# A change to a kernel

A Trainium2 kernel in raw Bass. Each change is traced through the code before it is run; then its result is given, and at the end why.

## The inputs

From the reference program:

~~~python
D_MODEL = 2048
BATCH = 1
SEQ = 256
DEPTH = 1
CHUNK = 64
Q_BLOCK = 128
HEAD_DIM = 128
D_MIX = D_MODEL
D_SB = D_MIX // 2
D_CH = D_MIX - D_SB
N_HEADS_SB = D_SB // HEAD_DIM
N_HEADS_CH = D_CH // HEAD_DIM
LEFT_CHUNKS = 8
BAND = LEFT_CHUNKS + 1
REL_CLIP = 256
N_REL = REL_CLIP + CHUNK
D_IN = 4 * D_SB + 4 * D_CH
NORM_EPS = 1e-6
NEG_BIG = -1e30
MLA_NOPE = 128
MLA_ROPE = 64
MLA_V = 128
MLA_HEADS = D_MODEL // MLA_V
MLA_Q_RANK = 768
MLA_KV_RANK = 512
MLA_QK = MLA_NOPE + MLA_ROPE
ROPE_THETA = 10000.0
SWA_HEAD_DIM = 64
SWA_HEADS = D_MODEL // SWA_HEAD_DIM
SWA_KV_HEADS = 4
SWA_GROUP = SWA_HEADS // SWA_KV_HEADS
WINDOW = 128
BLOCK = 128
REL_BUCKETS = 32
REL_MAX_DIST = 128
D_FF = 5632
CONV_WIDTH = 3
EPS = 1e-6
NEG = -1e30
MLA_IN = MLA_Q_RANK + MLA_KV_RANK + MLA_ROPE
SWA_Q = SWA_HEADS * SWA_HEAD_DIM
SWA_KV = SWA_KV_HEADS * SWA_HEAD_DIM
N_BRANCH = 2
IN_COLS = MLA_IN + SWA_Q + 2 * SWA_KV + N_BRANCH * D_MODEL
_drawn_inputs = setup_inputs
def setup_inputs(seed=0):
    out = dict(first_inputs(seed))
    for name, value in second_inputs(seed + 1).items():
        if name != "x":
            out[name + "_2"] = value
    return out
def setup_inputs(seed=0):
    import zlib
    import numpy as np
    out = dict(_drawn_inputs(seed))
    spreads = {}
    factors = {'norm_g': 6.122,
     'q_norm_g': 8.0,
     'k_norm_g': 8.0,
     'rel_bias': 8.0,
     'g_q_lat_2': 50.392,
     'g_kv_lat_2': 23.096,
     'sinks_2': 56.128,
     'conv_b_2': 200.0,
     'c_2': 3.509,
     'w_ada_2': 3.298,
     'b_ada_2': 8.0,
     'g_pre_mix_2': 8.0,
     'g_post_mix_2': 8.0,
     'w_in_2': 4.818,
     'w_uq_2': 5.144,
     'w_ukv_2': 4.839,
     'rel_bias_2': 44.38,
     'w_o_2': 4.82,
     'g_pre_ffn_2': 8.0,
     'g_post_ffn_2': 8.0,
     'w_up_2': 4.689,
     'conv_w_2': 4.679,
     'w_down_2': 4.686}
    for name, (base, spread) in spreads.items():
        noise = np.random.default_rng([zlib.crc32(name.encode()), seed]).standard_normal(out[name].shape)
        drawn = base * np.exp(spread * noise) if base else spread * noise
        out[name] = __import__('jax').numpy.asarray(drawn.astype(out[name].dtype))
    for name, factor in factors.items():
        out[name] = (out[name] * factor).astype(out[name].dtype)
    return out
~~~

## The kernel

This version passes the check below. Parts that the changes do not touch are left out, as marked.

~~~python
from contextlib import ExitStack, contextmanager
import numpy as np
import concourse.bass as bass
from concourse import mybir
F32 = mybir.dt.float32
F32R = mybir.dt.float32r
BF16 = mybir.dt.bfloat16
ALU = mybir.AluOpType
ACT = mybir.ActivationFunctionType
AX = mybir.AxisListType
ds = bass.ds
P = 128
SEQ = 256
ST = SEQ // P
D = 2048
KT = D // P
PANEL = 512
SLOTS = KT // 2
AHEAD = 3
RING = 4
EPS = 1e-6
NEG = -1e30
HD = 128
N_A = N_B = 8
CHUNK = 64
REL_CLIP = 256
N_REL = REL_CLIP + CHUNK
MLA_H, ROPE, Q_RANK, KV_RANK = 16, 64, 768, 512
# ... lines 29 to 32 left out
FF = 5632
FT = FF // P
# ... lines 35 to 37 left out
C_ADA, C_CONVB, C_CONVW = 128, 256, 384
PARAM_ROWS = [108, 96, FT * 2, FT * 2, FT * 2, FT * 2]
SH1, SC1, GT1, SH2, SC2, GT2 = range(6)
class Tally:
    def __init__(self, eng, credits):
        self.eng, self.credits = eng, credits
# ... lines 44 to 47 left out
        if self.i is not None and key in self.stride:
# ... lines 49 to 52 left out
    def ready(self, sem, k=1):
        return self._next(("ready", sem.name), k) + self.credits.get(sem.name, 0)
    def free(self, sem, k=1):
        return self._next(("free", sem.name), k)
    def skip(self, sem, k=1, what="ready"):
        self._next((what, sem.name), k)
    @contextmanager
    def loop(self, n, **strides):
        keys = {}
        for name, k in strides.items():
            what, sem = name.split("_", 1)
            keys[(what, sem)] = k
        before = dict(self.count)
        with self.eng.Fori(0, n) as i:
            self.i, self.stride = i, keys
            yield i
            self.i = None
        for key in {*self.count, *keys}:
            moved = self.count.get(key, 0) - before.get(key, 0)
            if moved != keys.get(key, 0):
                raise ValueError(f"{key}: moved {moved}, stride {keys.get(key, 0)}")
            self.count[key] = before.get(key, 0) + n * moved
def block_kernel(nc, x, norm_g, w_in, q_norm_g, k_norm_g, rel_bias, w_out, c_2, w_ada_2, b_ada_2,
# ... lines 76 to 79 left out
    with ctx:
# ... lines 81 to 83 left out
        credits = {"chunk_used": RING, "acc_free0": 1, "acc_free1": 1,
# ... lines 85 to 89 left out
        def sem(name):
            s = ctx.enter_context(nc.semaphore(name))
            semaphores[name] = s
            return s
        raw = sb("raw", [P, RING, 1024])
        w_hi = sb("w_hi", [P, RING, 1024], F32R)
        w_lo = sb("w_lo", [P, RING, 1024], F32R)
        aT_hi = sb("aT_hi", [P, KT, SEQ], F32R)
        aT_lo = sb("aT_lo", [P, KT, SEQ], F32R)
# ... lines 99 to 101 left out
        arena = sb("arena", [P, 19584])
        def rows(at, width):
            return arena[:, at:at + ST * width].rearrange("p (s n) -> p s n", s=ST)
        X = rows(0, D)
        QKV_B = rows(0, 3 * N_B * HD)
        QKV_A = rows(6144, 3 * N_A * HD)
        ADA_1 = arena[:, 12288:12288 + 2 * D]
        ADA_SC2 = arena[:, 16384:16384 + D]
        PARAM = arena[:, 16384:16384 + 768].rearrange("p (t n) -> p t n", t=6)
        Q = rows(0, MLA_H * (HD + ROPE))
        KV = rows(6144, MLA_H * 2 * HD)
        LATR = rows(6144, LAT)
        QS = rows(14336, SWA_H * SWA_D)
        KVS = rows(18432, 2 * SWA_G * SWA_D)
        KR = rows(19456, ROPE)
        MIX = rows(4096, D)
        G_MIX = arena[:, 8192:8192 + D]
# ... lines 119 to 124 stand in the diff
        ADA_GT2 = arena[:, 17408:17408 + D]
        stage = sb("stage", [P, ST, 2, HD])
        qkT = sb("qkT", [P, 2 * SEQ])
        s_sb = sb("s_sb", [P, 2, 384])
        pT = sb("pT", [P, 2, 384])
        bias = sb("bias", [P, 1024])
# ... lines 131 to 145 left out
        stat = sb("stat", [P, 16])
# ... lines 147 to 152 left out
        squares = sb("squares", [P, 4 * ST])
# ... lines 154 to 156 left out
        PS = ctx.enter_context(nc.psum_tensor("PS", [P, 8, 512], F32))
        B_T, B_S0, B_S1, B_P, B_O = 2, 3, 4, 5, 7
        B_G = 6
        B_UP1 = 4
# ... lines 161 to 164 left out
        conv_g = [s_sb[:, 0, 0:SEQ], pT[:, 0, 0:SEQ]]
        conv_u = [s_sb[:, 1, 0:SEQ], pT[:, 1, 0:SEQ]]
# ... lines 167 to 170 left out
        landed = [sem(f"landed{i}") for i in range(RING)]
        hi_ready, lo_ready = sem("hi_ready"), sem("lo_ready")
        chunk_used = sem("chunk_used")
# ... lines 174 to 178 left out
        ada_done = sem("ada_done")
# ... lines 180 to 183 left out
        stored = sem("stored")
# ... lines 185 to 189 left out
        var_ready, std_ready = sem("var_ready"), sem("std_ready")
# ... lines 191 to 201 left out
        sb_w_done, sb_o_ready, sb_o_done = sem("sb_w_done"), sem("sb_o_ready"), sem("sb_o_done")
        ada_cols, mod_ready = sem("ada_cols"), sem("mod_ready")
        win_cols, win_ready, win_stored = sem("win_cols"), sem("win_ready"), sem("win_stored")
        x_saved = sem("x_saved")
        kr_staged, kr_T, kr_ready = sem("kr_staged"), sem("kr_T"), sem("kr_ready")
        acc_zeroed, row_landed, ffn_row_landed = sem("acc_zeroed"), sem("row_landed"), sem("ffn_row_landed")
# ... lines 208 to 215 stand in the diff
        block = ctx.enter_context(nc.Block())
        PE_PANEL = dict(ready_lo_ready=8, free_acc_free0=1, free_acc_free1=1)
        LANDED = {f"ready_landed{r}": 16 for r in range(RING)}
        ACT_PANEL = dict(**{k: 2 * v for k, v in LANDED.items()}, free_chunk_used=8)
        DVE_PANEL = dict(ready_hi_ready=8)
        START_B = (1, 3)
        COLUMNS = ((0, 1), (2, 3), (4,), (5,), (6,), (7,), (), ())
        def due(slot, after, start, before):
            j, odd = divmod(slot - after, 2)
            who = start if j >= 0 else before
            return None if odd or who is None else (*who, j % 4)
        N_PANELS = 16 + 4 + 3 + 1 + 6 + 8 + 4 + 4 + 4 + 4
        @block.sync
        def _(sp):
            T = Tally(sp, credits)
            n_raw, n_ada, n_bias = [0], [0], [0]
            def load(src, first=False):
                m = n_raw[0]
                n_raw[0] += 1
                if not first:
                    sp.wait_ge(lo_ready, T.ready(lo_ready))
# ... lines 237 to 239 left out
                sp.dma_start(dst, src).then_inc(landed[m % RING], 16)
            def load_chunk(w, j, c0, first=False):
                load(w[2 * P * j:2 * P * (j + 1), ds(c0, PANEL)].rearrange("(k p) n -> p k n", p=P), first)
            def load_ada(row, c0):
                j = n_ada[0] % 2
                n_ada[0] += 1
                sp.wait_ge(ada_done, T.free(ada_done))
                sp.dma_start(ada_raw[:, j, :], w_ada_2[0, ds(row, P), c0:c0 + 1024]).then_inc(ada_landed[j], 16)
# ... lines 248 to 266 left out
            for s in range(ST):
                sp.dma_start(X[:, s, :], x[0, s * P:(s + 1) * P, :]).then_inc(x_landed, 16)
            for j in range(2):
                load_chunk(W_IN, j, 4 * N_A * HD, first=True)
            for t, r, src, n in [(0, C_NORM, norm_g, KT), (0, C_PREMIX, g_pre_mix_2, KT),
# ... lines 272 to 275 left out
                sp.dma_start(PARAM[r:r + n, t, :], src.rearrange("a (r n) -> (a r) n", n=P)).then_inc(par_landed, 16)
            sp.dma_start(PARAM[0:2 * FT, 3:6, :], conv_w_2[0].rearrange("t (r n) -> r t n", n=P)).then_inc(par_landed, 16)
# ... lines 278 to 280 left out
            sp.dma_start(sink[:], bass.AP(sinks_2.tensor, 0, [[0, P], [1, SWA_H]])).then_inc(misc_landed, 16)
            sp.dma_start(hot, bucket_hot).then_inc(misc_landed, 16)
            sp.wait_ge(const_ready, 1)
            sp.dma_start(table[0:BUCKETS, :], rel_bias_2).then_inc(misc_landed, 16)
# ... lines 285 to 289 left out
            def chunk_bias(h):
                b = n_bias[0] % 2
                n_bias[0] += 1
                sp.wait_ge(bias_used, T.free(bias_used))
                for q0 in (0, CHUNK):
                    first, end = 2 * P * b + CHUNK - q0, 2 * P * (b + 1)
                    src = bass.AP(rel_bias.tensor, h * N_REL, [[1, CHUNK], [1, end - first]])
                    sp.dma_start(bias[q0:q0 + CHUNK, first:end], src).then_inc(bias_landed[b], 16)
# ... lines 298 to 334 left out
            def window_bias(i, slot):
# ... lines 336 to 340 left out
                sp.wait_ge(bias_used, T.free(bias_used))
# ... lines 342 to 344 left out
            sp.wait_ge(win_stored, 16)
            sp.wait_ge(s_read, T.ready(s_read, N_B + MLA_H))
# ... lines 347 to 352 left out
            def load_down(kt, half):
                load(w_down_2[0, ds(kt * P, P), 1024 * half:1024 * (half + 1)])
            panels(4, W_O, 0, lambda j: load_up(j, 0), ada_piece(SH2, 8), free_ada_done=4)
            def up_panel(p, kt=None, last=False):
                for slot in range(SLOTS):
                    if slot + RING < SLOTS:
                        load_up(slot + RING, p * 256)
                    elif last:
                        load_down(slot // 2 - 2, slot % 2)
                    else:
                        load_up(slot + RING - SLOTS, p * 256 + 256)
                    if kt is not None and slot in (1, 5):
                        load_ada(kt * P, GT2 * D + 1024 * (slot // 4))
            up_panel(0)
            with T.loop(KT, ready_lo_ready=8, free_ada_done=2) as i:
                up_panel(i + 1, i)
            with T.loop(4, ready_lo_ready=8) as i:
                up_panel(i + (KT + 1))
            up_panel(21, last=True)
            with T.loop(FT // 2 - 1, ready_lo_ready=4) as i:
# ... lines 373 to 386 stand in the diff
            def select(dst, keep_if, base, channel, step, fill):
                return nc.gpsimd.affine_select(out=dst, in_=dst, compare_op=keep_if, fill=fill, base=base,
                                               pattern=[[step, dst.shape[1]]], channel_multiplier=channel)
            for k, (dst, v) in enumerate(((ident, 0.0), (ident_b, 0.0), (tri, -1.0), (below, 1.0), (neg_b, NEG),
                                          (ones, 1.0), (minus1, -1.0), (zero_c, 0.0))):
                nc.gpsimd.memset(dst[:], v).then_inc(pool_step, 1)
# ... lines 393 to 407 left out
            def stage_sb(h):
                pool.wait_ge(sb_transposed, T.free(sb_transposed))
# ... lines 410 to 412 left out
            pool.wait_ge(acc_free[1], credits["acc_free1"] + 9)
            pool.wait_ge(qk_transposed, credits["qk_transposed"] + N_B)
# ... lines 415 to 418 left out
            for s in range(ST):
                nc.gpsimd.dma_start(X[:, s, :], x[0, s * P:(s + 1) * P, :]).then_inc(x_again, 16)
            pool.wait_ge(s_read, credits["s_read"] + N_B)
# ... lines 422 to 425 left out
            def rope(dst, src, done):
                half = ROPE // 2
                nc.gpsimd.tensor_tensor(tmp_r[:, :, 0:half], src[:, :, half:ROPE], sinT[:, :, 0:half], ALU.mult)
                nc.gpsimd.tensor_tensor(tmp_r[:, :, half:ROPE], src[:, :, 0:half], sinT[:, :, half:ROPE], ALU.mult)
                nc.gpsimd.tensor_tensor(dst, src, cosT, ALU.mult).then_inc(pool_step, 1)
                pool.wait_ge(pool_step, T.ready(pool_step))
                nc.gpsimd.tensor_tensor(dst, dst, tmp_r, ALU.add).then_inc(done, 1)
# ... lines 433 to 438 left out
            for s in range(ST):
                nc.gpsimd.dma_start(x1_dram[s * P:(s + 1) * P, :], X[:, s, :]).then_inc(x_saved, 16)
            pool.wait_ge(rope_landed, 32)
            pool.wait_ge(acc_free[1], credits["acc_free1"] + 16 + 4 + 3)
            rope(stage_r, KR[:], kr_staged)
            pool.wait_ge(kr_T, 1)
            def stage_mla(h):
                pool.wait_ge(qk_transposed, T.free(qk_transposed))
# ... lines 447 to 449 left out
            pool.wait_ge(acc_free[1], credits["acc_free1"] + 16 + 4 + 4 + 6 + 1)
# ... lines 451 to 454 left out
            pool.wait_ge(o_ready, credits["o_ready"] + N_B + MLA_H // 2)
            nc.gpsimd.memset(ADA_GT1, 0.0).then_inc(acc_zeroed, 1)
            def stage_swa(group, j):
                pool.wait_ge(qk_transposed, T.free(qk_transposed))
# ... lines 459 to 464 left out
            pool.wait_ge(acc_free[1], credits["acc_free1"] + 16 + 4 + 4 + 6 + 8 + 1)
# ... lines 466 to 468 left out
            pool.wait_ge(o_ready, credits["o_ready"] + N_B + MLA_H)
# ... lines 470 to 472 left out
            pool.wait_ge(gates_used, credits["gates_used"] + 4 + 4 + 4)
            nc.gpsimd.dma_start(B_MIX, bass.AP(b_ada_2.tensor, GT1 * D, [[0, P], [1, D]])).then_inc(row_landed, 16)
            for s in range(ST):
                nc.gpsimd.dma_start(X[:, s, :], x1_dram[s * P:(s + 1) * P, :]).then_inc(x_again, 16)
            pool.wait_ge(rows_T, 8 + 8 + 8 + 5 + 8)
            nc.gpsimd.memset(ADA_GT2, 0.0).then_inc(acc_zeroed, 1)
            pool.wait_ge(acc_zeroed, 6)
# ... lines 480 to 490 stand in the diff
            n = [0]
            def split():
                m = n[0]
                n[0] += 1
                act.wait_ge(landed[m % RING], T.ready(landed[m % RING], 16))
                act.wait_ge(chunk_used, T.free(chunk_used))
                nc.scalar.activation(w_hi[:, m % RING, :], raw[:, m % RING, :], ACT.Copy).then_inc(hi_ready, 1)
            give(act, "qkT_full", "pT_full", "sb_qkT", "sb_w_done")
            nc.scalar.preload_act_table_set("natural_log_exp_and_others")
            def square(src, total):
                width = src.shape[-1]
                dst = full[:, 0:width] if width <= PANEL else \
                    PS[:, B_T:B_T + 4, :].rearrange("p b n -> p (b n)")[:, 0:width]
                nc.scalar.activation(dst, src, ACT.Square, accum_out=total).then_inc(act_step, 1)
                act.wait_ge(act_step, T.ready(act_step))
            def root(at, n=ST):
                act.wait_ge(std_ready, T.ready(std_ready))
                r = stat[:, 8 + at:8 + at + n]
                nc.scalar.activation(r, stat[:, at:at + n], ACT.Ln).then_inc(act_step, 1)
                act.wait_ge(act_step, T.ready(act_step))
                nc.scalar.activation(r, r, ACT.Exp, scale=-0.5).then_inc(var_ready, 1)
            def columns_hi(j, dst, gain=None, shift=None, banks=B_T):
                act.wait_ge(rows_T, T.ready(rows_T))
                bank = PS[:, banks + j % 4, :]
# ... lines 515 to 527 left out
            def after_T(kind, j=0):
                act.wait_ge(qk_transposed, T.ready(qk_transposed))
                act.wait_ge(scores_done, T.free(scores_done))
# ... lines 531 to 539 left out
            def after_S(kind, i=None, j=None):
                act.wait_ge(nm_full, T.ready(nm_full))
                act.wait_ge(p_transposed, T.free(p_transposed))
# ... lines 543 to 545 left out
                for e in range(n):
# ... lines 547 to 549 left out
                    for t, (a, b) in enumerate(((0, P), (P, 384))):
                        last = nc.scalar.activation(s_sb[:, e, a:b], s_sb[:, e, a:b], ACT.Exp,
                                                    bias=smx[:, 4 + n * t + e:5 + n * t + e],
                                                    accum_out=smx[:, 8 + n * t + e:9 + n * t + e])
                last.then_inc(p_done, 1)
            def after_P(kind):
                act.wait_ge(p_transposed, T.ready(p_transposed))
                act.wait_ge(o_ready, T.free(o_ready))
# ... lines 558 to 560 left out
            def squares_b(p):
                for s in range(ST):
                    act.wait_ge(acc_free[s], T.ready(acc_free[s]))
                    for j in range(PANEL // HD):
                        nc.scalar.activation(full[:, 0:HD], QKV_B[:, s, ds(p * PANEL + j * HD, HD)], ACT.Square,
                                             accum_out=mean_b[:, s, ds(p * (PANEL // HD) + j, 1)]).then_inc(act_step, 1)
                        act.wait_ge(act_step, T.ready(act_step))
            def sb_T():
                act.wait_ge(sb_transposed, T.ready(sb_transposed))
                act.wait_ge(sb_zdone, T.free(sb_zdone))
# ... lines 571 to 684 left out
            act.nop().then_inc(var_ready, 1)
# ... lines 686 to 701 left out
            for slot in range(SLOTS):
                split()
                if slot == 0:
# ... lines 705 to 708 left out
                    act.nop().then_inc(var_ready, 1)
# ... lines 710 to 715 left out
            nc.scalar.activation(krT, PS[0:ROPE, B_O, 0:SEQ], ACT.Copy).then_inc(kr_ready, 1)
            act.wait_ge(x_saved, 32)
            for c in range(3):
                for _ in range(QT):
                    split()
                for half in range(2):
                    for s in range(ST):
                        products(s if half else 0, QT)
                        nc.scalar.activation(Q[:, s, 1024 * c + PANEL * half:1024 * c + PANEL * (half + 1)],
                                             PS[:, 2 * half + s, :], ACT.Copy).then_inc(acc_free[s], 1)
# ... lines 726 to 744 left out
            def mix_squares(p):
                for s in range(ST):
                    products(s)
                    square(PS[:, s, :], squares[:, ds(p + 4 * s, 1)])
                    act.nop().then_inc(gate_ready, 1)
            first_panel(aT_hi)
            nc.scalar.preload_act_table_set("natural_log_exp_and_others")
            mix_squares(0)
            with T.loop(3, **GATED, ready_act_step=2) as i:
                for slot in range(SLOTS):
                    split()
                mix_squares(i + 1)
            act.nop().then_inc(var_ready, 1)
            root(0)
            for j in range(2 * ST):
                s, half = j // 2, j % 2
                act.wait_ge(x2_ready, j + 1)
                square(X[:, s, 1024 * half:1024 * (half + 1)], squares[:, 2 * s + half:2 * s + half + 1])
# ... lines 763 to 773 stand in the diff
                last.then_inc(conv_a, 1)
# ... lines 775 to 816 stand in the diff
            T = Tally(dve, credits)
            n = [0]
            def split():
                m = n[0]
                n[0] += 1
                dve.wait_ge(hi_ready, T.ready(hi_ready))
                nc.vector.tensor_tensor(w_lo[:, m % RING, :], raw[:, m % RING, :], w_hi[:, m % RING, :].bitcast(F32),
                                        ALU.subtract).then_inc(lo_ready, 1)
            def link(ins):
                ins.then_inc(dve_step, 1)
                dve.wait_ge(dve_step, T.ready(dve_step))
            give(dve, "acc_free0", "acc_free1", "ada_done", "s_read", "o_done", "bias_used", "conv_d", "y_done", "gates_used",
                 "sb_o_done")
            def products(s, chunks=SLOTS):
                if s == 0:
                    dve.wait_ge(acc_ready, T.ready(acc_ready))
                else:
                    dve.wait_ge(chunk_used, T.ready(chunk_used, chunks))
# ... lines 835 to 853 left out
            def ada(acc, half, kt):
# ... lines 855 to 858 left out
                dve.wait_ge(ada_done, T.ready(ada_done, 0))
                nc.vector.scalar_tensor_tensor(out=part, in0=ada_raw[:, j, :], scalar=silu_c[:, ds(kt, 1)],
                                               in1=part, op0=ALU.mult, op1=ALU.add).then_inc(ada_done, 1)
                T.skip(ada_done)
            n_ada = [0]
            def mod_columns(parts, more=False):
                dve.wait_ge(ada_cols, T.ready(ada_cols))
                for j, part in enumerate(parts):
                    base = mod[:, part, :] if more else col[:, C_ADA + KT * part:C_ADA + KT * (part + 1)]
# ... lines 868 to 870 left out
            def gain(j, g, part):
                dve.wait_ge(mod_ready, T.ready(mod_ready, 0))
                nc.vector.scalar_tensor_tensor(out=gains[:, j, :], in0=mod[:, part, :], scalar=1.0,
                                               in1=col[:, g:g + KT], op0=ALU.add, op1=ALU.mult).then_inc(mod_ready, 1)
                dve.wait_ge(mod_ready, T.ready(mod_ready))
            def mean(at, widths, parts=1):
                dve.wait_ge(var_ready, T.ready(var_ready))
# ... lines 878 to 889 left out
            def inverse_rms(at, n=ST):
                dve.wait_ge(var_ready, T.ready(var_ready))
                newton(stat[:, 8 + at:8 + at + n], stat[:, at:at + n], smx[:, 0:n])
# ... lines 893 to 897 left out
            def columns_lo(j, dst, hi, gain=None, shift=None, banks=B_T):
                dve.wait_ge(aT_hi_ready, T.ready(aT_hi_ready))
                bank = PS[:, banks + j % 4, :]
# ... lines 901 to 908 left out
                if gain is not None:
# ... lines 910 to 914 left out
                    bank = full
# ... lines 916 to 1191 left out
            dve.wait_ge(gates_used, credits["gates_used"] + 4 + 4 + 4)
            nc.vector.nop().then_inc(rows_ready, 2)
            def o_slot(slot):
                ada_piece(ADA_SH2[1], 0, slot, 8)
                if slot in (3, 6):
                    half = slot // 6
                    cols = slice(1024 * half, 1024 * (half + 1))
                    dve.wait_ge(spread_done, half + 1)
                    dve.wait_ge(row_landed, 32)
                    nc.vector.tensor_tensor(B_MIX[:, cols], PS[:, B_G:B_G + 2, :].rearrange("p b n -> p (b n)"),
                                            B_MIX[:, cols], ALU.add).then_inc(g_read, 1)
                    dve.wait_ge(g_read, half + 1)
                    link(nc.vector.tensor_tensor(G_MIX[:, cols], B_MIX[:, cols], G_MIX[:, cols], ALU.mult))
            def o_out(i):
                for s in range(ST):
                    gated(s, squares=True)
                    nc.vector.tensor_tensor(MIX[:, s, ds(i * PANEL, PANEL)], PS[:, s, :], G_MIX[:, ds(i * PANEL, PANEL)],
                                            ALU.mult).then_inc(acc_free[s], 1)
            dve.wait_ge(acc_zeroed, 5)
            first_panel(o_slot, aT_lo, aT_hi)
            o_out(0)
            with T.loop(3, **OUTP, ready_gate_ready=2) as i:
                for slot in range(SLOTS):
                    split()
# ... lines 1216 to 1218 left out
            inverse_rms(0)
            for s in range(ST):
                dve.wait_ge(acc_free[s], 1 + N_PANELS)
            dve.wait_ge(x_again, 64)
            for j in range(2 * ST):
                s, cols = j // 2, slice(1024 * (j % 2), 1024 * (j % 2 + 1))
                nc.vector.scalar_tensor_tensor(out=X[:, s, cols], in0=MIX[:, s, cols], scalar=stat[:, 8 + s:9 + s],
                                               in1=X[:, s, cols], op0=ALU.mult, op1=ALU.add).then_inc(x2_ready, 1)
            mod_columns((SH2,), more=True)
# ... lines 1228 to 1237 stand in the diff
                            op0=ALU.mult, op1=ALU.add)
                    if tap:
                        link(last)
                last.then_inc(conv_d, 1)
            def product(pair, b):
# ... lines 1243 to 1249 stand in the diff
                        taps(before + (slot - 1), slot - 1, (0 if odd else B_UP1) + slot - 1)
                    if slot in (4, 5):
# ... lines 1252 to 1257 stand in the diff
            UP = dict(ready_hi_ready=16, ready_conv_a=4, ready_dve_step=4, ready_conv_s=4)
            with T.loop(8, **UP, ready_ada_landed0=32, ready_ada_landed1=32, ready_ada_done=4) as i:
                up_panel(i * 4, True, i * 2)
                up_panel(i * 4 + 2, False, i * 2 + 1)
# ... lines 1262 to 1302 stand in the diff
            n = [0]
            give(pe, "chunk_used", "qk_transposed", "scores_done", "p_transposed", "o_ready", "sb_transposed",
                 "sb_zdone", "sb_cum", "sb_o_ready")
            def three(dst, a_hi, a_lo, w_h, w_l, first, last, weights_first=False):
                if weights_first:
                    passes = ((w_h, a_hi), (w_h, a_lo), (w_l, a_hi))
                else:
                    passes = ((a_hi, w_h), (a_hi, w_l), (a_lo, w_h))
                for j, (l, r) in enumerate(passes):
                    mm = pe.matmul(dst, l, r, start=first and j == 0, stop=last and j == 2)
                return mm
            def chunk(slot, kts, a_hi=None, a_lo=None, width=PANEL, k0=0):
                a_hi, a_lo = a_hi or aT_hi, a_lo or aT_lo
                m = n[0] % RING
                n[0] += 1
                pe.wait_ge(lo_ready, T.ready(lo_ready))
                wh = w_hi[:, m, :].rearrange("p (k n) -> p k n", k=2)
                wl = w_lo[:, m, :].rearrange("p (k n) -> p k n", k=2)
                for s in range(ST):
                    if slot == 0:
                        pe.wait_ge(acc_free[s], T.free(acc_free[s]))
                    for k in range(2):
                        kt = 2 * slot + k
                        mm = three(PS[:, s, 0:width], a_hi[:, k0 + kt, s * P:(s + 1) * P], a_lo[:, k0 + kt, s * P:(s + 1) * P],
                                   wh[:, k, 0:width], wl[:, k, 0:width], kt == 0, kt == kts - 1)
                    if slot == kts // 2 - 1 and s == 0:
                        mm.then_inc(acc_ready, 1)
                mm.then_inc(chunk_used, 1)
# ... lines 1331 to 1340 left out
            def first_panel(src, scale=None, banks=B_T, step=None, need=lambda slot: slot + 1):
                step = step or (lambda slot: chunk(slot, KT))
                pe.wait_ge(rows_ready, T.ready(rows_ready, 2))
                base = T.ready(aT_ready, 8) - 8
                for j in range(4):
                    transpose_group(j, src, scale, banks)
                for slot in range(SLOTS):
                    pe.wait_ge(aT_ready, base + need(slot))
# ... lines 1349 to 1351 left out
            def spread(acc, bank, parts):
                for b, part in enumerate(parts):
                    mm = pe.matmul(PS[:, bank + b, :], ones[:], acc[:, PANEL * part:PANEL * (part + 1)], start=True,
                                   stop=True)
                mm.then_inc(spread_done, 1)
            def ada_reduce(acc, parts=1):
                for k in range(parts * KT):
                    mm = pe.matmul(PS[:, B_O, k:k + 1], acc[:, P * k:P * (k + 1)], ones[:, 0:1], start=True, stop=True)
                mm.then_inc(ada_cols, 1)
            def head_T(kind, j=0):
                pe.wait_ge(stage_full, T.ready(stage_full))
                pe.wait_ge(qkT_full, T.free(qkT_full))
# ... lines 1364 to 1370 left out
            def head_S(kind):
                pe.wait_ge(qkT_full, T.ready(qkT_full))
                pe.wait_ge(s_read, T.free(s_read))
                for e in range(2 if kind == "swa" else 1):
                    p0, p1 = (SWA_D * e, SWA_D * (e + 1)) if kind == "swa" else (0, P)
                    for t in range(ST):
                        dst = PS[:, B_S0 + e, P * t:P * t + P * (t + 1)]
                        mm = pe.matmul(dst, qkT[p0:p1, P * t:P * (t + 1)], qkT[p0:p1, SEQ:SEQ + P * (t + 1)],
                                       start=True, stop=kind != "mla")
                        if kind == "mla":
                            mm = pe.matmul(dst, qrT[:, P * t:P * (t + 1)], krT[:, 0:P * (t + 1)], start=False, stop=True)
# ... lines 1382 to 1389 left out
            def head_O(kind, v, heads=1, w=HD):
                pe.wait_ge(pT_full, T.ready(pT_full))
                pe.wait_ge(o_done, T.free(o_done))
                for e in range(heads):
# ... lines 1394 to 1396 left out
                    mm = pe.matmul(dst, pT[:, e, 2 * P:3 * P], v(1), start=False, stop=True)
# ... lines 1398 to 1490 left out
            base = T.ready(aT_ready, 5) - 5
# ... lines 1492 to 1505 left out
            pe.wait_ge(ada_done, credits["ada_done"] + 64 + 32)
            pe.wait_ge(mod_ready, 1)
            ada_reduce(ADA_SC2)
            for c in range(3):
                for kt in range(QT):
                    m = n[0] % RING
                    n[0] += 1
                    pe.wait_ge(lo_ready, T.ready(lo_ready))
                    for half in range(2):
                        for s in range(ST):
                            if kt == 0 and half == 0:
                                pe.wait_ge(acc_free[s], T.free(acc_free[s], 2 if c else 1))
                            cols = slice(PANEL * half, PANEL * (half + 1))
                            mm = three(PS[:, 2 * half + s, :], latT_hi[:, kt, s * P:(s + 1) * P],
                                       latT_lo[:, kt, s * P:(s + 1) * P], w_hi[:, m, cols], w_lo[:, m, cols],
                                       kt == 0, kt == QT - 1)
                            if kt == QT - 1 and (half, s) != (1, 1):
                                mm.then_inc(acc_ready, 1)
                    mm.then_inc(chunk_used, 1)
            for s in range(ST):
                T.skip(acc_free[s], 1, "free")
            pe.wait_ge(ada_done, credits["ada_done"] + 64 + 32 + 16)
# ... lines 1528 to 1544 left out
            def o_step(slot):
                chunk(slot, KT)
                if slot in (2, 5):
                    if slot == 2:
                        pe.wait_ge(ada_done, credits["ada_done"] + 64 + 32 + 16 + 32)
# ... lines 1550 to 1556 left out
            pe.wait_ge(ada_done, credits["ada_done"] + 64 + 96)
            ada_reduce(ADA_SH2[1])
            def up_chunk(slot, odd):
                m = n[0] % RING
                n[0] += 1
                pe.wait_ge(lo_ready, T.ready(lo_ready))
                wh = w_hi[:, m, :].rearrange("p (k n) -> p k n", k=4)
                wl = w_lo[:, m, :].rearrange("p (k n) -> p k n", k=4)
                for e in range(2):
                    if slot == 0:
                        pe.wait_ge(conv_d, T.free(conv_d))
                    for k in range(4):
                        kt = 4 * (slot // 2) + k
                        mm = three(PS[:, (B_UP1 if odd else 0) + 2 * (slot % 2) + e, 0:SEQ], aT_hi[:, kt, :], aT_lo[:, kt, :],
                                   wh[:, k, P * e:P * (e + 1)], wl[:, k, P * e:P * (e + 1)],
                                   kt == 0, kt == KT - 1, weights_first=True)
                mm.then_inc(chunk_used, 1)
            pe.wait_ge(acc_free[0], 1 + N_PANELS)
            pe.wait_ge(acc_free[1], 1 + N_PANELS)
            first_panel(lambda s, k: X[:, s, P * k:P * (k + 1)], lambda k: 0, B_UP1, lambda slot: up_chunk(slot, False),
                        lambda slot: 2 * (slot // 2) + 2)
            with T.loop(10, ready_lo_ready=16, free_conv_d=4) as i:
                for odd in (True, False):
                    for slot in range(SLOTS):
# ... lines 1581 to 1614 stand in the diff
        "rope_cos", "rope_sin", "bucket_hot"]
def rope_tables():
    inv = (np.float32(10000.0) ** (-np.arange(0, ROPE, 2, dtype=np.float32) / np.float32(ROPE))).astype(np.float32)
    angle = np.arange(SEQ, dtype=np.float32)[:, None] * inv[None, :]
    cos, sin = np.cos(angle).astype(np.float32), np.sin(angle).astype(np.float32)
    return np.concatenate([cos, cos], 1), np.concatenate([-sin, sin], 1)
# ... lines 1621 to 1647 left out
~~~

## The check

Each version is built for the chip and then run in the instruction-level simulator with its race detector on. The run must end, and the outputs must be finite and agree with the reference within bounds. A version can fail by a data race, a semaphore race, a deadlock, NaN or inf, wrong values, a read of memory that it has not written, or a refusal by the build. The simulator fills memory that was never written with NaN and refuses most reads of bytes that still belong to an earlier tile.

## Change 1, to the kernel above

~~~diff
--- before.py
+++ after.py
@@ -119,6 +119,7 @@
         G_FFN = arena[:, 4096:4096 + D]
         H_FFN = rows(6144, D)
         YT = arena[:, 6144:6144 + FT * SEQ].rearrange("p (f t) -> p f t", f=FT)
+        JUNK = arena[:, 10240:10240 + 8 * PANEL].rearrange("p (b n) -> p b n", b=8)
         B_MIX = arena[:, 4096:4096 + D]
         ADA_GT1 = arena[:, 6144:6144 + D]
         ADA_SH2 = [arena[:, at:at + D] for at in (14336, 10240)]
@@ -208,8 +209,8 @@
         spread_done, g_read, g_copied = sem("spread_done"), sem("g_read"), sem("g_copied")
         conv_a, conv_d, conv_s, y_done = sem("conv_a"), sem("conv_d"), sem("conv_s"), sem("y_done")
         y_hi, y_ready = sem("y_hi"), sem("y_ready")
-        down_done, y_scaled, fin_ready, last_ready = (
-            sem("down_done"), sem("y_scaled"), sem("fin_ready"), sem("last_ready"))
+        down_done, bank_squared, h_ready, fin_ready = (
+            sem("down_done"), sem("bank_squared"), sem("h_ready"), sem("fin_ready"))
         def give(eng, *names):
             for name in names:
                 eng.nop().then_inc(semaphores[name], credits[name])
@@ -373,14 +374,11 @@
                 for j in range(2):
                     for half in range(2):
                         load_down(i * 2 + (2 + j), half)
-            for j in range(2 * ST):
-                s, cols = j // 2, slice(1024 * (j % 2), 1024 * (j % 2 + 1))
-                if j < 2 * ST - 1:
-                    sp.wait_ge(fin_ready, j + 1)
-                else:
-                    sp.wait_ge(last_ready, 1)
+            for j in range(4 * ST):
+                s, cols = j // 4, slice(PANEL * (j % 4), PANEL * (j % 4 + 1))
+                sp.wait_ge(fin_ready, j + 1)
                 sp.dma_start(out[0, s * P:(s + 1) * P, cols], X[:, s, cols]).then_inc(stored, 16)
-            sp.wait_ge(stored, 16 * 2 * ST)
+            sp.wait_ge(stored, 16 * 4 * ST)
         @block.gpsimd
         def _(pool):
             T = Tally(pool, credits)
@@ -480,11 +478,6 @@
             nc.gpsimd.dma_start(ADA_GT2[0:1, :], b_ada_2[:, GT2 * D:(GT2 + 1) * D]).then_inc(ffn_row_landed, 16)
             pool.wait_ge(rows_ready, 12)
             nc.gpsimd.dma_start(G_FFN, bass.AP(g_post_ffn_2.tensor, 0, [[0, P], [1, D]])).then_inc(ffn_row_landed, 16)
-            for j in range(2 * ST - 1):
-                cols = slice(1024 * (j % 2), 1024 * (j % 2 + 1))
-                pool.wait_ge(y_scaled, j + 1)
-                nc.gpsimd.tensor_tensor(X[:, j // 2, cols], X[:, j // 2, cols], H_FFN[:, j // 2, cols], ALU.add)\
-                    .then_inc(fin_ready, 1)
         @block.scalar
         def _(act):
             T = Tally(act, credits)
@@ -763,11 +756,13 @@
             act.nop().then_inc(var_ready, 1)
             root(2)
             act.wait_ge(mod_ready, T.ready(mod_ready, 4))
-            def taps(pair, b, bank):
-                if b == 0:
+            def taps(pair, b, bank, parts=(0, 1)):
+                if b == 0 and len(parts) == 2:
                     act.wait_ge(chunk_used, T.ready(chunk_used, SLOTS))
-                act.wait_ge(y_done, T.free(y_done))
-                for k, (dst, tile) in enumerate(((conv_g[b], pair), (conv_u[b], pair + FT))):
+                if 0 in parts:
+                    act.wait_ge(y_done, T.free(y_done))
+                for k in parts:
+                    dst, tile = ((conv_g[b], pair), (conv_u[b], pair + FT))[k]
                     last = nc.scalar.activation(dst, PS[:, bank + 2 * k, 0:SEQ], ACT.Identity,
                                                 bias=col[:, ds(tile + C_CONVB, 1)],
                                                 scale=col[:, ds(tile + (C_CONVW + 2 * P), 1)])
@@ -775,42 +770,55 @@
             def silu(b):
                 act.wait_ge(conv_d, T.ready(conv_d))
                 nc.scalar.activation(conv_g[b], conv_g[b], ACT.Silu).then_inc(conv_s, 1)
-            def up_panel(before, odd):
+            def y_split(kt, slot):
+                nc.scalar.activation(aT_hi[:, slot, :], YT[:, ds(kt, 1), :].rearrange("p a t -> p (a t)"),
+                                     ACT.Copy).then_inc(y_hi, 1)
+            def up_panel(before, odd, last=False):
                 for slot in range(SLOTS):
                     split()
                     if slot < 2:
                         taps(before + slot, slot, (0 if odd else B_UP1) + slot)
                     if slot in (3, 4):
                         silu(slot - 3)
+                        if last:
+                            y_split(slot - 3, slot - 3)
+                    if last and slot == 6:
+                        act.wait_ge(spread_done, 3)
+                        nc.scalar.activation(ADA_GT2, PS[:, 0:4, :].rearrange("p b n -> p (b n)"), ACT.Copy)\
+                            .then_inc(g_copied, 1)
+                    if last and slot == 7:
+                        for b in range(2):
+                            taps(42 + b, b, B_UP1 + b, (0,))
             first_panel(aT_hi, lambda k: gains[:, 1, k:k + 1], lambda k: mod[:, SH2, k:k + 1], banks=B_UP1)
             with T.loop(10, **{k: 4 * v for k, v in LANDED.items()}, free_chunk_used=16,
                         ready_chunk_used=16, free_y_done=4, ready_conv_d=4) as i:
                 up_panel(i * 4, True)
                 up_panel(i * 4 + 2, False)
-            up_panel(40, True)
-            for b in range(2):
-                taps(42 + b, b, B_UP1 + b)
-            act.wait_ge(spread_done, 3)
-            nc.scalar.activation(ADA_GT2, PS[:, 0:4, :].rearrange("p b n -> p (b n)"), ACT.Copy).then_inc(g_copied, 1)
+            up_panel(40, True, last=True)
             for b in range(2):
                 silu(b)
-            def y_split(kt, slot):
-                nc.scalar.activation(aT_hi[:, slot, :], YT[:, ds(kt, 1), :].rearrange("p a t -> p (a t)"),
-                                     ACT.Copy).then_inc(y_hi, 1)
-            y_split(0, 0)
+            act.wait_ge(chunk_used, T.ready(chunk_used, SLOTS))
+            for b in range(2):
+                taps(42 + b, b, B_UP1 + b, (1,))
+            split()
+            split()
+            split()
+            y_split(2, 0)
+            split()
             act.wait_ge(y_done, credits["y_done"] + FT)
-            with T.loop(FT // 2 - 1, **LANDED, free_chunk_used=4) as i:
+            with T.loop(FT // 2 - 2, **LANDED, free_chunk_used=4) as i:
                 for j in range(2):
                     split()
-                    y_split(i * 2 + (j + 1), (j + 1) % 2)
+                    y_split(i * 2 + (j + 3), (j + 1) % 2)
                     split()
             split()
             y_split(FT - 1, 1)
             nc.scalar.preload_act_table_set("natural_log_exp_and_others")
             for s in range(ST):
-                act.wait_ge(down_done, s + 1)
-                nc.scalar.activation(H_FFN[:, s, :], PS[:, 4 * s:4 * s + 4, :].rearrange("p b n -> p (b n)"),
-                                     ACT.Square, accum_out=stat[:, s:s + 1]).then_inc(var_ready, 1)
+                for b in range(4):
+                    act.wait_ge(down_done, 4 * s + b + 1)
+                    nc.scalar.activation(JUNK[:, 4 * s + b, :], PS[:, 4 * s + b, :], ACT.Square,
+                                         accum_out=squares[:, 4 * s + b:4 * s + b + 1]).then_inc(bank_squared, 1)
                 root(s, 1)
         @block.vector
         def _(dve):
@@ -1228,10 +1236,11 @@
             mean(2, [D], 2)
             inverse_rms(2)
             diagonals(2)
-            def taps(pair, b, bank):
+            def taps(pair, b, bank, parts=(0, 1)):
                 dve.wait_ge(conv_a, T.ready(conv_a))
                 for tap, shift in ((1, 1), (0, 2)):
-                    for k, (dst, tile) in enumerate(((conv_g[b], pair), (conv_u[b], pair + FT))):
+                    for k in parts:
+                        dst, tile = ((conv_g[b], pair), (conv_u[b], pair + FT))[k]
                         last = nc.vector.scalar_tensor_tensor(
                             out=dst[:, shift:SEQ], in0=PS[:, bank + 2 * k, 0:SEQ - shift],
                             scalar=col[:, ds(tile + (C_CONVW + P * tap), 1)], in1=dst[:, shift:SEQ],
@@ -1243,7 +1252,11 @@
                 dve.wait_ge(conv_s, T.ready(conv_s))
                 nc.vector.tensor_tensor(YT[:, ds(pair, 1), :].rearrange("p a t -> p (a t)"), conv_g[b], conv_u[b],
                                         ALU.mult).then_inc(y_done, 1)
-            def up_panel(before, odd, kt=None):
+            def y_split(kt, slot):
+                dve.wait_ge(y_hi, T.ready(y_hi))
+                nc.vector.tensor_tensor(aT_lo[:, slot, :], YT[:, ds(kt, 1), :].rearrange("p a t -> p (a t)"),
+                                        aT_hi[:, slot, :].bitcast(F32), ALU.subtract).then_inc(y_ready, 1)
+            def up_panel(before, odd, kt=None, last=False):
                 for slot in range(SLOTS):
                     split()
                     if slot in (1, 2):
@@ -1252,6 +1265,12 @@
                         product(before + (slot - 4), slot - 4)
                     if slot in (0, 6) and kt is not None:
                         ada(ADA_GT2, slot // 6, kt)
+                    if last and slot == 7:
+                        dve.wait_ge(y_done, credits["y_done"] + FT - 2)
+                        for b in range(2):
+                            y_split(b, b)
+                        for b in range(2):
+                            taps(42 + b, b, B_UP1 + b, (0,))
             first_panel(lambda slot: None, aT_lo, aT_hi, lambda k: gains[:, 1, k:k + 1], lambda k: mod[:, SH2, k:k + 1],
                         banks=B_UP1)
             dve.wait_ge(ffn_row_landed, 32)
@@ -1262,41 +1281,58 @@
             with T.loop(2, **UP) as i:
                 up_panel(i * 4 + 32, True)
                 up_panel(i * 4 + 34, False)
-            up_panel(40, True)
+            up_panel(40, True, last=True)
             for b in range(2):
-                taps(42 + b, b, B_UP1 + b)
+                taps(42 + b, b, B_UP1 + b, (1,))
+            split()
+            dve.wait_ge(conv_d, credits["conv_d"] + FT + 2)
             for b in range(2):
                 product(42 + b, b)
-            def y_split(kt, slot):
-                dve.wait_ge(y_hi, T.ready(y_hi))
-                nc.vector.tensor_tensor(aT_lo[:, slot, :], YT[:, ds(kt, 1), :].rearrange("p a t -> p (a t)"),
-                                        aT_hi[:, slot, :].bitcast(F32), ALU.subtract).then_inc(y_ready, 1)
-            dve.wait_ge(y_done, credits["y_done"] + FT - 2)
-            y_split(0, 0)
+            split()
+            split()
+            y_split(2, 0)
+            split()
             dve.wait_ge(y_done, credits["y_done"] + FT)
-            dve.wait_ge(g_copied, 1)
-            nc.vector.tensor_tensor(G_FFN, ADA_GT2, G_FFN, ALU.mult)
-            with T.loop(FT // 2 - 1, ready_hi_ready=4, ready_y_hi=2) as i:
+            with T.loop(FT // 2 - 2, ready_hi_ready=4, ready_y_hi=2) as i:
                 for j in range(2):
                     split()
-                    y_split(i * 2 + (j + 1), (j + 1) % 2)
+                    y_split(i * 2 + (j + 3), (j + 1) % 2)
                     split()
             split()
             y_split(FT - 1, 1)
-            for s in range(ST):
-                dve.wait_ge(var_ready, T.ready(var_ready))
+            dve.wait_ge(g_copied, 1)
+            link(nc.vector.tensor_tensor(G_FFN, ADA_GT2, G_FFN, ALU.mult))
+            def gained(s, b):
+                dve.wait_ge(bank_squared, 4 * s + b + 1)
+                nc.vector.tensor_tensor(H_FFN[:, s, PANEL * b:PANEL * (b + 1)], PS[:, 4 * s + b, :],
+                                        G_FFN[:, PANEL * b:PANEL * (b + 1)], ALU.mult).then_inc(h_ready, 1)
+            def mean_square(s):
+                dve.wait_ge(bank_squared, 4 * s + 4)
                 v = stat[:, s:s + 1]
+                link(nc.vector.tensor_reduce(v, squares[:, 4 * s:4 * s + 4], AX.X, ALU.add))
                 nc.vector.tensor_scalar(v, v, 1.0 / D, EPS, ALU.mult, ALU.add).then_inc(std_ready, 1)
-                inverse_rms(s, 1)
-                for half in range(2):
-                    cols = slice(1024 * half, 1024 * (half + 1))
-                    nc.vector.scalar_tensor_tensor(
-                        out=H_FFN[:, s, cols],
-                        in0=PS[:, 4 * s + 2 * half:4 * s + 2 * half + 2, :].rearrange("p b n -> p (b n)"),
-                        scalar=stat[:, 8 + s:9 + s], in1=G_FFN[:, cols], op0=ALU.mult, op1=ALU.mult)\
-                        .then_inc(y_scaled, 1)
-            dve.wait_ge(y_scaled, 2 * ST)
-            nc.vector.tensor_tensor(X[:, 1, 1024:], X[:, 1, 1024:], H_FFN[:, 1, 1024:], ALU.add).then_inc(last_ready, 1)
+            def final(s, b):
+                cols = slice(PANEL * b, PANEL * (b + 1))
+                nc.vector.scalar_tensor_tensor(out=X[:, s, cols], in0=H_FFN[:, s, cols], scalar=stat[:, 8 + s:9 + s],
+                                               in1=X[:, s, cols], op0=ALU.mult, op1=ALU.add).then_inc(fin_ready, 1)
+            for b in range(4):
+                gained(0, b)
+            mean_square(0)
+            gained(1, 0)
+            inverse_rms(0, 1)
+            dve.wait_ge(h_ready, 4)
+            final(0, 0)
+            gained(1, 1)
+            final(0, 1)
+            final(0, 2)
+            final(0, 3)
+            gained(1, 2)
+            mean_square(1)
+            gained(1, 3)
+            inverse_rms(1, 1)
+            dve.wait_ge(h_ready, 8)
+            for b in range(4):
+                final(1, b)
         @block.tensor
         def _(pe):
             T = Tally(pe, credits)
@@ -1581,34 +1617,53 @@
                         up_chunk(slot, odd)
             for slot in range(SLOTS):
                 up_chunk(slot, True)
-            pe.wait_ge(ada_done, credits["ada_done"] + 64 + 96 + 32)
-            pe.wait_ge(conv_d, credits["conv_d"] + FT - 2)
-            spread(ADA_GT2, 0, range(4))
-            pe.wait_ge(g_copied, 1)
-            def down(j, first=False, last=False):
-                pe.wait_ge(y_ready, T.ready(y_ready))
-                at = [(n[0] + half) % RING for half in range(2)]
-                n[0] += 2
-                for s in range(ST):
-                    if first and s == 1:
-                        pe.wait_ge(conv_d, credits["conv_d"] + FT)
-                    for half in range(2):
-                        if s == 0:
-                            pe.wait_ge(lo_ready, T.ready(lo_ready))
-                        for c in range(2):
-                            cols = slice(PANEL * c, PANEL * (c + 1))
-                            mm = three(PS[:, 4 * s + 2 * half + c, :], aT_hi[:, j, s * P:(s + 1) * P],
-                                       aT_lo[:, j, s * P:(s + 1) * P], w_hi[:, at[half], cols], w_lo[:, at[half], cols],
-                                       first, last)
-                        if s == ST - 1 and not last:
-                            mm.then_inc(chunk_used, 1)
+                if slot == 4:
+                    pe.wait_ge(ada_done, credits["ada_done"] + 64 + 96 + 32)
+                    pe.wait_ge(conv_d, credits["conv_d"] + FT - 2)
+                    spread(ADA_GT2, 0, range(4))
+            def down(j, at, s, half, first, last, lo=False, used=False):
+                if lo:
+                    pe.wait_ge(lo_ready, T.ready(lo_ready))
+                for c in range(2):
+                    cols = slice(PANEL * c, PANEL * (c + 1))
+                    mm = three(PS[:, 4 * s + 2 * half + c, :], aT_hi[:, j, s * P:(s + 1) * P],
+                               aT_lo[:, j, s * P:(s + 1) * P], w_hi[:, at, cols], w_lo[:, at, cols], first, last)
                     if last:
                         mm.then_inc(down_done, 1)
-            down(0, first=True)
-            with T.loop(FT // 2 - 1, ready_y_ready=2, ready_lo_ready=4) as i:
+                if used:
+                    mm.then_inc(chunk_used, 1)
+            def taken():
+                n[0] += 2
+                return [(n[0] - 2 + half) % RING for half in range(2)]
+            pe.wait_ge(g_copied, 1)
+            at = [taken(), taken()]
+            for s in range(ST):
+                if s == 1:
+                    pe.wait_ge(conv_d, credits["conv_d"] + FT + 2)
                 for j in range(2):
-                    down((j + 1) % 2)
-            down(1, last=True)
+                    if s == 0:
+                        pe.wait_ge(y_ready, T.ready(y_ready))
+                    for half in range(2):
+                        down(j, at[j][half], s, half, j == 0, False, lo=s == 0, used=s == 1)
+            with T.loop(FT // 2 - 2, ready_y_ready=2, ready_lo_ready=4) as i:
+                for j in range(2):
+                    pe.wait_ge(y_ready, T.ready(y_ready))
+                    here = taken()
+                    for s in range(ST):
+                        for half in range(2):
+                            down(j, here[half], s, half, False, False, lo=s == 0, used=s == 1)
+            at = [taken(), taken()]
+            base = T.ready(lo_ready, 4) - 4
+            for j in range(2):
+                T.skip(y_ready)
+            for s in range(ST):
+                for half in range(2):
+                    for j in range(2):
+                        if s == 0 and half == 0:
+                            pe.wait_ge(y_ready, FT - 1 + j)
+                        if s == 0:
+                            pe.wait_ge(lo_ready, base + 2 * j + half + 1)
+                        down(j, at[j][half], s, half, False, j == 1)
 _INS = ["x", "norm_g", "w_in", "q_norm_g", "k_norm_g", "rel_bias", "w_out", "c_2", "w_ada_2", "b_ada_2", "g_pre_mix_2",
         "g_post_mix_2", "w_in_2", "g_q_lat_2", "w_uq_2", "g_kv_lat_2", "w_ukv_2", "rel_bias_2", "sinks_2", "w_o_2",
         "g_pre_ffn_2", "g_post_ffn_2", "w_up_2", "conv_w_2", "conv_b_2", "w_down_2",
~~~

### Trace

1. Hunks in order.
- JUNK is added: arena columns 10240 to 14336, eight 512-wide slots.
- `y_scaled` and `last_ready` go; `bank_squared` and `h_ready` come.
- SP stores eight 512-column pieces, each on `fin_ready`.
- Pool loses its final adds.
- ACT: `taps` gains `parts`. In the last panel, `y_split` of tiles 0 and 1, the ADA_GT2 copy and the gate taps move inside. The down loop goes from 21 to 20 trips, and squares run per bank.
- DVE: the matching split of taps, early `y_split`, and a new tail (`gained`, `mean_square`, `final`).
- PE: `spread` moves after slot 4 of the last panel. The first two down tiles are regrouped by s, and the last two by s and half.

2. How far do splits run ahead of PE? The down phase has 44 tiles × 2 = 88 chunks. The old ACT code after its last panel did 21×4+1 = 85 splits. Three must therefore be ahead, which agrees with `AHEAD = 3`; the body of `first_panel` is left out. So slot k of `up_panel` splits chunk k+3. The new ACT count is 3+1+20×4+1 = 85, and DVE's is 1+2+1+80+1 = 85. They agree.

3. What does a split prove? `act.wait_ge(chunk_used, T.free(chunk_used))` with credit RING = 4 means that chunk m needs chunk m−4 used. In the last panel (21), call its chunks c0 to c7 and the down chunks d0 to d87. Slot 3 splits c6 and needs c2. Slot 6 splits d1 and needs c5. Slot 7 splits d2 and needs c6.

4. Does the early `y_split(0, 0)` in slot 3 overwrite aT_hi while PE reads it? PE reads `kt = 4 * (slot // 2) + k`, so tiles 0 to 3 are read only in slots 0 and 1. The slot 3 split proved c2 used, and the Trainium skill's TensorE page says matmuls complete in program order. `y_split(1, 1)` in slot 4 is later still. DVE writes aT_lo[0] and [1] only after `y_hi`, so it inherits that order. YT tiles 0 and 1 were produced about twenty panels earlier, and the `y_done` waits in `taps` cover them.

5. `spread(ADA_GT2, 0, range(4))` writes banks 0 to 3 in mid-panel. Panel 21 is odd and accumulates in banks 4 to 7, so no open group shares a bank. Panel 20 used banks 0 to 3. Its pairs 40 and 41 finish when `conv_d` reaches credits+42, which is exactly the wait `FT - 2`. Can that wait block? DVE does those taps in slots 1 and 2, with chunks c4 and c5, which need only c0 and c1 used. It cannot block.

6. The ACT copy at slot 6 waits `spread_done` 3, and PE issues the spread before slot 5. ADA_GT2 occupies 17408 to 19456, while YT ends at 6144+44×256 = 17408, so they do not overlap. PE waits `g_copied` before its first down write to banks 0 to 3.

7. Gate taps in slot 7 read banks 4 and 5. Is that sum complete? Banks are `4 + 2 * (slot % 2) + e`, so the even slots fill 4 and 5, ending at slot 6 with kt 15. The d2 split proved c6 used. PE's slot 7 writes 6 and 7 meanwhile, which are other banks. The overwrite of conv_g is guarded by `if 0 in parts: act.wait_ge(y_done, ...)`. That wait asks for the 43rd and 44th counts, after the products of pairs 40 and 41 (the credit value itself is left out). Those products read conv_u as well, so the part 1 taps need no second wait.

8. `conv_d` now counts 42+2+2 = 46 = FT+2. ACT's `silu` waits take 43 and 44, the two gate taps in DVE order. DVE waits FT+2 before `product`, closing its own read-after-write on conv_u; `conv_s` closes conv_g. PE waits FT+2 before touching banks 4 to 7 at s = 1, so every tap reader there has finished. ACT's up taps wait `T.ready(chunk_used, SLOTS)`, which covers c7.

9. Is there a cycle at the start of the down phase? PE at s = 0 needs d0 to d3 and `y_ready` 1 and 2. DVE supplies both `y_split`s in slot 7; d3 follows the up taps and needs c7 used. d4 needs d0 used, which comes at s = 1 after `conv_d` FT+2, and DVE finishes those taps before asking for d4. There is no cycle.

10. Ring reuse of aT: d5 needs d1 used, then `y_split(2, 0)` runs; tile 0's last read is d1 at s = 1. First loop trip: d7 needs d3, then tile 3 goes to slot 1; d9 needs d5, then tile 4 goes to slot 0. A middle trip, i = 10: tiles 23 and 24, slots 1 and 0, same spacing. Last trip, i = 19: tiles 41 and 42. Finally d87 needs d83, the last chunk of tile 41, and then tile 43 is split. PE's first block and loop mark d0 to d83 as used. No trip fails.

11. PE's last block: `base` is the old lo count, and waits base+1, +3, +2, +4 match d84, d86, d85, d87. `y_ready` is 43 then 44, and DVE's increments are 2+1+40+1 = 44. `down_done` rises in the order s, half, c, so bank 4s+b is finished at 4s+b+1, as ACT waits.

12. JUNK and H_FFN lie over YT. `down_done` ≥ 1 follows PE's wait on `y_ready` 44, hence every ACT and DVE read of YT. H_FFN is 6144 to 10240 and JUNK starts at 10240. H_FFN is written after `bank_squared`, so it inherits this too. Squares of bank b and PE's later writes use different banks, and DVE's PSUM read waits `bank_squared`, so the collision that the Trainium skill's PSUM page warns of (reads included) does not arise there.

13. Tail order. ACT squares banks 0 to 3, then `root(0, 1)` waits `std_ready`; DVE reaches `mean_square(0)` needing only four squares. `gained(1, 0)` waits 5, which ACT gives after its root. Then `mean_square(1)` needs 8, with `gained(1, 2)` before it needing 7. This finishes. `var_ready` lost both the square's increment and DVE's matching wait, leaving one per `inverse_rms`.

14. Same-engine hazards: the vector page says DRAIN does not make a read after write safe. G_FFN is linked, the reduce is linked before its in-place scaling, and `h_ready` 4 and 8 precede the finals. The `newton` body is left out. `squares` has 4×ST = 8 columns, enough for 4s+b. `gained` has one PSUM input, which is legal.

15. Stores: finals run in order (0,0) to (1,3), equal to j = 4s+b, and the ending wait is 16×8 = 128. Pool no longer writes X, and its removed waits go with the removed semaphore.

16. Nothing found fails. The riskiest new access is the gate tap on banks 4 and 5 while PE still runs slot 7; the `chunk_used` wait inside the slot 7 `split()` closes it, given the three-chunk lead. The residual doubt lies in omitted bodies. The forecast is that the version passes.

Verdict before the run: it passes the check (chance of passing: 87 in 100).

### Result

The version passed the check. It also gave the right result on a Trainium2 chip.

## Why change 1 passed

A near version failed with a data race:

~~~text
PsumBankConflict: PSUM bank conflict (core 0): DVE READ(PS) and the earlier Activation READ(PS) both use PSUM bank 0, partitions 0-31, and nothing orders them: the earlier instruction is Activation instruction #1368 and engine DVE is only synchronized with Activation instructions through #1367.
Prior Instruction I-4573 : ACT Activation wait:S[down_done]>=1 out=[dt.float32@arena_set+10240:[[19584, 128], [1, 512]], dt.float32@squares_set:[[8, 128], [1, 1]]] in=[dt.float32@PS_set:[[4096, 128], [1, 512]], 0, 1, 0] func=ActivationFunctionType.Square 
[cut]
~~~

From that version to this one:

~~~diff
--- before.py
+++ after.py
@@ -210,5 +210,6 @@
         conv_a, conv_d, conv_s, y_done = sem("conv_a"), sem("conv_d"), sem("conv_s"), sem("y_done")
         y_hi, y_ready = sem("y_hi"), sem("y_ready")
-        down_done, h_ready, fin_ready = sem("down_done"), sem("h_ready"), sem("fin_ready")
+        down_done, bank_squared, h_ready, fin_ready = (
+            sem("down_done"), sem("bank_squared"), sem("h_ready"), sem("fin_ready"))
         def give(eng, *names):
             for name in names:
@@ -817,7 +818,6 @@
                 for b in range(4):
                     act.wait_ge(down_done, 4 * s + b + 1)
-                    last = nc.scalar.activation(JUNK[:, 4 * s + b, :], PS[:, 4 * s + b, :], ACT.Square,
-                                                accum_out=squares[:, 4 * s + b:4 * s + b + 1])
-                last.then_inc(var_ready, 1)
+                    nc.scalar.activation(JUNK[:, 4 * s + b, :], PS[:, 4 * s + b, :], ACT.Square,
+                                         accum_out=squares[:, 4 * s + b:4 * s + b + 1]).then_inc(bank_squared, 1)
                 root(s, 1)
         @block.vector
@@ -1304,9 +1304,9 @@
             link(nc.vector.tensor_tensor(G_FFN, ADA_GT2, G_FFN, ALU.mult))
             def gained(s, b):
-                dve.wait_ge(down_done, 4 * s + b + 1)
+                dve.wait_ge(bank_squared, 4 * s + b + 1)
                 nc.vector.tensor_tensor(H_FFN[:, s, PANEL * b:PANEL * (b + 1)], PS[:, 4 * s + b, :],
                                         G_FFN[:, PANEL * b:PANEL * (b + 1)], ALU.mult).then_inc(h_ready, 1)
             def mean_square(s):
-                dve.wait_ge(var_ready, T.ready(var_ready))
+                dve.wait_ge(bank_squared, 4 * s + 4)
                 v = stat[:, s:s + 1]
                 link(nc.vector.tensor_reduce(v, squares[:, 4 * s:4 * s + 4], AX.X, ALU.add))
@@ -1325,9 +1325,9 @@
             gained(1, 1)
             final(0, 1)
+            final(0, 2)
+            final(0, 3)
             gained(1, 2)
-            final(0, 2)
+            mean_square(1)
             gained(1, 3)
-            mean_square(1)
-            final(0, 3)
             inverse_rms(1, 1)
             dve.wait_ge(h_ready, 8)
~~~

The fragile place is the tail, where both ACT and DVE read each finished bank. ACT runs `ACT.Square` on `PS[:, 4 * s + b, :]`, and `gained` reads the same bank on DVE.

In the near version both waited on `down_done` at `4 * s + b + 1`, so PE ordered each reader but nothing ordered them against each other. Its message names that pair: an ACT Square with `wait:S[down_done]>=1` and a DVE read, both on PSUM bank 0, partitions 0-31, "nothing orders them". That the DVE read is `gained(0, 0)` is likely; its instruction is cut off.

Here each square carries `.then_inc(bank_squared, 1)`, and `gained` begins with `dve.wait_ge(bank_squared, 4 * s + b + 1)`. ACT squares in bank order, so count 4s+b+1 means that bank's square has completed. `mean_square` waits `4 * s + 4`, all four sums of that s.

The deciding rule comes from the message and the Trainium skill's PSUM page: two different engines on one bank and quadrant collide, reads against reads included. By that page the near version risks `PSUM_COLLISION` and wrong reads on a chip (no chip run of it is shown). This version's right chip result is its own evidence.

The trace in hindsight. Step 12 decided it: it notes that "DVE's PSUM read waits `bank_squared`" and that reads count as collisions. Step 13 shows the new waits end: 4 squares before `mean_square(0)`, then 5, 7 and 8.

Step 15 is false in "Pool no longer writes X": only the final adds left; Pool still issues the earlier loads into X that increment `x_again`. The store count, 16×8 = 128, holds.

The other counts recompute: 85 splits on each engine, `conv_d` 46, `y_ready` 44. Steps 2 to 5, 7, 9 and 10 rest on a three-chunk lead inferred with the ACT and DVE bodies of `first_panel` left out, and step 14 on an unseen `newton`; the pass raises no objection to either. Step 16 ranks the gate tap as riskiest, while the near run failed at the squares.

To carry over. When a tail is split per PSUM bank so that ACT and DVE both read each bank, check that one reader waits on the other's completion for that bank, not only on the matmul's semaphore.
